# A change to a kernel

A Trainium2 kernel in raw Bass. Each change is traced through the code before it is run; then its result is given, and at the end why.

## The inputs

From the reference program:

~~~python
D_MODEL = 1024
BATCH = 1
SEQ = 256
DEPTH = 2
GRID_W = 64
CTX_LEN = 256
N_MIXERS = 2
N_MAMBA = (DEPTH + 1) // 2
N_HYENA = DEPTH // 2
DEEPNORM_ALPHA = (2 * DEPTH) ** 0.25
DEEPNORM_BETA = (8 * DEPTH) ** -0.25
LN_EPS = 1e-5
RMS_EPS = 1e-5
SSM_INNER = 2 * D_MODEL
SSM_HEAD_DIM = 64
SSM_HEADS = SSM_INNER // SSM_HEAD_DIM
SSM_GROUPS = 4
SSM_STATE = 128
SSM_CHUNK = 128
SSM_CONV = 3
SSM_CONV_DIM = SSM_INNER + 2 * SSM_GROUPS * SSM_STATE
SSM_IN_DIM = SSM_INNER + SSM_CONV_DIM + 2 * SSM_HEADS
HYENA_ORDER = 2
HYENA_SHORT = 3
HYENA_EMB = 33
HYENA_FF = 64
HYENA_INNER_MLPS = 2
HYENA_STEEP_DECAY = 0.3
HYENA_GENTLE_DECAY = 1.5
HYENA_TARGET = 1e-2
HYENA_NORM_EPS = 1e-6
PEER_HEADS = 8
PEER_NKEYS = 128
PEER_EXPERTS = PEER_NKEYS * PEER_NKEYS
PEER_DK = 256
PEER_TOPK = 16
PEER_BLOCK = 128
kernel_name = 'hybrid_ssd_hyena_peer_dit'
~~~

The reference program's inputs, by name, type and shape:

~~~text
x: float32 [1, 256, 1024]
c: float32 [1, 1024]
ctx: float32 [1, 256, 1024]
c_ctx: float32 [1024]
ada_w: float32 [2, 1024, 6144]
ada_b: float32 [2, 6144]
ln_g: float32 [2, 2, 1024]
ln_b: float32 [2, 2, 1024]
m_w_in: float32 [1, 1024, 5184]
m_conv_w: float32 [1, 3, 3, 3072]
m_conv_b: float32 [1, 3072]
m_a_log: float32 [1, 2, 32]
m_dt_bias: float32 [1, 2, 32]
m_d: float32 [1, 32]
m_norm_w: float32 [1, 2048]
m_w_out: float32 [1, 2048, 1024]
h_w_in: float32 [1, 1024, 3072]
h_conv_w: float32 [1, 3, 3072]
h_conv_b: float32 [1, 3072]
h_f_w1: float32 [1, 33, 64]
h_f_b1: float32 [1, 64]
h_f_w2: float32 [1, 2, 64, 64]
h_f_b2: float32 [1, 2, 64]
h_f_w3: float32 [1, 64, 4096]
h_freq: float32 [1, 64]
h_bias: float32 [1, 2, 1024]
h_w_out: float32 [1, 1024, 1024]
p_wq: float32 [2, 1024, 2048]
p_k1: float32 [2, 8, 128, 128]
p_k2: float32 [2, 8, 128, 128]
p_u: float32 [2, 16384, 1024]
p_v: float32 [2, 16384, 1024]
~~~

## The kernel

This version passes the check below. Parts that the changes do not touch are left out, as marked.

~~~python
import math
from contextlib import ExitStack
import concourse.bass as bass
from concourse import mybir
F32 = mybir.dt.float32
F32R = mybir.dt.float32r
U32 = mybir.dt.uint32
ACT = mybir.ActivationFunctionType
ALU = mybir.AluOpType
AX = mybir.AxisListType
P = 128
D = 1024
KD = D // P
# ... lines 14 to 20 left out
INNER = 2 * D
# ... lines 22 to 92 left out
    def use(self, key, bank):
        assert key not in self.where, key
        self.where[key] = (bank, self.count[bank], 0)
        self.count[bank] += 1
# ... lines 97 to 108 left out
class Ring:
# ... lines 110 to 112 left out
    def add(self, block, done):
        self.blocks.append(block)
        self.done.append(done)
# ... lines 116 to 120 left out
        self.sem, self.n = sem, 0
# ... lines 122 to 129 left out
def build_in(nc, A, out, ctx):
    sems = {}
    def sem(name):
        if name not in sems:
            sems[name] = ctx.enter_context(nc.semaphore(name))
        return sems[name]
    def sb(scope, name, shape, dt=F32):
        return scope.enter_context(nc.sbuf_tensor(name, shape, dt))
    spare_row = sb(ctx, "expert_rows_spare", [P, 2 * D])
    cst = sb(ctx, "constants", [P, 7, P])
    vec = sb(ctx, "channel_vectors", [P, V_COLS])
    xres = sb(ctx, "x_residual", [P, TT, D])
    wring = [sb(ctx, f"weight_block{s}", [P, 2048]) for s in range(RING)]
    lnb = sb(ctx, "ln_gain_bias", [P, 2, D])
    gate = [sb(ctx, f"gate{j}", [P, D]) for j in range(2)]
    s_col = sb(ctx, "silu_c_columns", [P, KD, 2])
    silu_and_products = sb(ctx, "silu_c_row_and_products", [P, 2 * D])
    s_row, dotj = (silu_and_products[:, j * D:(j + 1) * D] for j in range(2))
# ... lines 148 to 157 left out
    with ExitStack() as s:
        hT = sb(s, "mixer_input_T", [P, KD, 2 * T])
        bcT = sb(s, "BC_T", [P, 8, T])
        work = sb(s, "conv_work_or_state2", [P, 4096])
# ... lines 162 to 180 left out
                sums_first = sb(q, "sum_rows", [P, 2, 4, P], F32R)
                EM0 = [sb(q, f"decay_times_cb{j}", [P, HPG, P]) for j in range(2)]
                xw = [sb(q, f"x_weighted{j}", [P, INNER]) for j in range(2)]
                S1 = sb(q, "state_ctx", [P, 2, INNER])
        with ExitStack() as x:
            sb(x, "first_x_tokens", [P, 2, INNER])
            dtw_split = sb(x, "dt_weights_split", [P, KD, P], F32R)
        with ExitStack() as x:
            sb(x, "first_x_tokens_", [P, 2, INNER])
            out_w = [sb(x, f"out_weights{j}", [P, 2, D]) for j in range(2)]
            uT = sb(x, "output_input_T", [P, TT, INNER // P, P])
            out_w += [sb(x, f"out_weights{j}", [P, 2, D]) for j in range(2, 6)]
    out_w = [bcT[:, :, :].rearrange("p a b -> p (a b)").rearrange("p (k c) -> p k c", k=2),
             btok[:, :, :].rearrange("p a b -> p (a b)").rearrange("p (k c) -> p k c", k=2)] + [w[:, :, :] for w in out_w]
    wdt = xtok[:, 1, 0:KD * 2 * HEADS].rearrange("p (k c) -> p k c", k=KD)
    dtrow = xtok[0:2 * HEADS, 1, KD * 2 * HEADS:KD * 2 * HEADS + 2 * T]
    dthi, dtlo = (dtw_split[:, :, c:c + 2 * HEADS] for c in (0, 2 * HEADS))
    dtw = lnb[:, :, :].rearrange("p a b -> p (a b)")[:, 0:1536].rearrange("p (n c) -> p n c", n=6)
    weighed = [lnb[:, :, :].rearrange("p a b -> p (a b)"), xw[0][:, :], xw[1][:, :]]
    EM = [EM0, [btok[:, 2 * d:2 * d + 2, :].rearrange("p a b -> p (a b)").rearrange("p (h b) -> p h b", h=HPG) for d in range(2)]]
    cbm = hT[:, 6:8, 0:P]
    minus_sums = hT[:, 6, P:2 * P].rearrange("p (a h) -> p a h", a=4)
    sums_second = sums_later[:, :, 0:2 * P].rearrange("p (d a) (b t) -> p d a b t", d=2, b=2)
    sum_rows = (sums_first[:, :, :, :].rearrange("p d (a b) t -> p d a b t", a=2), sums_second)
    skip = [gate[0][:, j * GW:(j + 1) * GW] for j in range(2)]
    step_floor, log_steps = (hT[:, 6 + j, 0:P] for j in range(2))
    one_or_pair = hT[:, 7, P:2 * P]
    a_twice = lnt[:, 0, 0:2 * P].rearrange("p (n s h) -> p n s h", n=4, s=2)
    sums, sums_rest = lnt[0:2 * HEADS, 0, :], lnt[:, 1, :]
    sums_hi = EM0[0][0:2 * HEADS, 0:4, :].rearrange("p a b -> p (a b)").bitcast(F32R)
    front_rows = [w.rearrange("p (m c) -> p m c", m=2) for w in (xw[0][:, :], xw[1][:, :], xtok[:, 3, :])]
    ones_row = lnt[0:1, 0, 0:P]
# ... lines 213 to 219 stand in the diff
    fw1 = hT[0:HY_EMB, 4, 64:128]
    fw2 = hT[0:HY_FF, 4, 128:256].rearrange("p (j b) -> p j b", j=2)
    feat = hT[0:HY_EMB, 5, 0:T]
    hid = hT[0:HY_FF, 0:4, 0:T]
# ... lines 224 to 229 stand in the diff
        prod = sb(s, "dot_products", [P, D])
        dg = [sb(s, f"weight_diagonal{j}", [P, P]) for j in range(DIAG)]
        sc = sb(s, "scores", [P, PH, TT, 2, NK])
        uv = [spare_row, sb(s, "expert_rows1", [P, 2 * D])]
        selv = sb(s, "selected_scores", [P, PSTEPS, TOPK])
        chosen = sb(s, "chosen_experts", [P, PSTEPS, TOPK], U32)
        gexp = sb(s, "gate_exponentials", [P, PSTEPS, TOPK])
        gates_ = sb(s, "expert_gates", [P, PSTEPS, TOPK])
        topv = sb(s, "top_values", [P, 2, TOPK])
        topi = sb(s, "top_indices", [P, 2, TOPK], U32)
        topf = sb(s, "top_indices_f", [P, 2, TOPK])
        gsum = sb(s, "gate_sums", [P, PSTEPS, 2])
        posr = sb(s, "position_parts", [P, 2, TOPK], U32)
        posf = sb(s, "position_parts_f", [P, 2, TOPK])
        pair = sb(s, "selected_pair", [P, 2, TOPK])
        seli = sb(s, "selected_positions", [P, TOPK], U32)
        half_index = sb(s, "half_row_indices", [P, 8, HALF_ROWS], U32)
        kT = sb(s, "keys_T", [P, NROW, P])
        left = sb(s, "scores_left", [P, 2, NK])
        cand = sb(s, "candidates", [P, TOPK * TOPK])
        cand_left = sb(s, "candidates_left", [P, TOPK * TOPK])
        pick = sb(s, "position_one_hot", [P, 2, TOPK, TOPK])
        dots = sb(s, "expert_dots", [P, PSTEPS, TOPK])
        gel = sb(s, "expert_gelu", [P, PSTEPS, TOPK])
        ew = sb(s, "expert_weights", [P, PSTEPS, TOPK])
        uv += [sb(s, f"expert_rows{j}", [P, 2 * D]) for j in (2, 3)]
        fc = sb(s, "filter_constants", [P, 2 * D])
        last_rows = sb(s, f"expert_rows{UVR - 1}", [P, 2 * D])
        uv += [sb(s, f"expert_rows{j}", [P, 2 * D]) for j in range(4, UVR - 1)] + [last_rows]
    early = sc[:, :, 0, :, :].rearrange("p r a k -> p r (a k)")
    w3 = early[:, 0:2, :]
    delta, rsn = early[:, 4:6, :], early[:, 6:8, :]
# ... lines 262 to 268 left out
    with ExitStack() as s:
# ... lines 270 to 272 left out
        gdiag = sb(s, "gate_diagonals", [P, D])
# ... lines 274 to 276 left out
        vtok = sb(s, "hyena_v_tokens", [P, TT, D])
        ytm = sb(s, "spectrum_tmp", [P, 4, 512])
        Yf = sb(s, "spectrum_product", [P, 4, D])
        sb(s, "filter_gap", [P, 2 * D])
        last = sb(s, f"hyena_weight_block{HYENA_RING - 1}", [P, 2048])
        hring = [sb(s, f"hyena_weight_block{j}", [P, 2048]) for j in range(HYENA_RING - 1)] + [last]
        hyf, hyt = (lnt[:, j, :].rearrange("p (c t) -> p c t", c=2) for j in range(2))
    hv = spare_row[:, :].rearrange("p (k t) -> p k t", k=KD)
    held_rows = (gate[1][:, :], gap[:, 0:D])
    held_gate_rows = [lnb, xres]
    def hyena_u(ct):
        return hx[:, ct, :] if ct < 2 * KD else hv[:, ct - 2 * KD, :]
    hdram = nc.dram_tensor("hidden_scratch", [HY_FF, T], F32).ap()
    def query_half(h):
        return (dotj, gate[2][:, :])[h].rearrange("p (k c) -> p k c", k=4)
    def spectrum(o, i, c):
        if i == 4:
            return gate[2 * o][:, c]
        n = 4 * o + i
        return wring[n // 2][:, (n % 2) * D + c.start:(n % 2) * D + c.stop]
    plan = BankPlan()
    full = [sem(f"bank{b}_full") for b in range(8)]
    read = [sem(f"bank{b}_read") for b in range(8)]
    def plan_peer(l):
        work_, sums = (2, 0) if l else (0, 2)
        for t in range(TT):
            for j in range(2):
                plan.use(("tT", l, t, j), (4, 0)[t] + j)
        for c in range(2):
            plan.use(("q0", l, 0, c), 6 + c)
            plan.use(("sc0", l, 0, c), 2 + c)
        for r in range(1, PH):
            tiled = () if l or r not in BY_TILE else (0,)
            plan.use(("q1", l, 0) if r == 1 else ("q", l, r, *tiled), 3 if r == 1 else work_ + r % 2)
            plan.use(("sc1", l, 0) if r == 1 else ("sc", l, r, *tiled), 6 + r % 2)
# ... lines 312 to 320 stand in the diff
        if l:
            plan.use(("q1", l, 1), 2)
            plan.use(("sc1", l, 1), 3)
        for i in range(4):
            if l == 0 and i % 2 == 0:
                plan.use(("q", l, BY_TILE[i // 2], 1), work_)
                plan.use(("sc", l, BY_TILE[i // 2], 1), work_ + 1)
            plan.use(("ln_row", l, i), work_ + i % 2)
        for t in range(TT):
            for h in range(2):
                plan.use(("tn", l, t, h), 4 + 2 * t + h)
        for j in range(4):
            plan.use(("peer_out", l, j), (sums + j) % 4)
        if l == 0:
            for m in range(PIECES):
                for t in range(TT):
                    for side in range(2):
                        plan.use(("hflt", m, t, side), 4 + side)
                plan.use(("hnorm", m), 4)
                for i in range(5):
                    plan.use(("hspec", m, i), 5 - i % 2)
    for row in range(2):
        for h in range(2):
            plan.use(("c_row", row, h), 4 + 2 * row + h)
    for p in range(FRONT_PARTS):
        plan.use(("ada0", p), 1 + p)
    for n in range(2):
        plan.use(("ada0_columns", n), 4 + n)
    plan.use("dt_rows", 5)
    plan.use("dt", 4)
    for ct in range(XBC_CT):
        plan.use(("xbc", ct), ct % 4)
    for n in range(CTX_CT):
        plan.use(("xT", n), 6 + n % 2)
    plan.use("decay", 4)
    plan.use("sums", 5)
    for d in range(2):
        for g in range(GROUPS):
            plan.use(("S1", d, g), 7 if (d, g) == (0, GROUPS - 1) else g)
        for g in range(GROUPS):
            plan.use(("S2", d, g), 4 + g)
    for c in range(2):
        for g in range(GROUPS):
            first = (c, g) == (0, 0)
            plan.use(("yoff", c, g, 0), 5 if first else 0)
            plan.use(("yoff", c, g, 1), 6 if first else 1)
            plan.use(("cb", c, g), 4 if first else 2)
            for d in range(2):
                plan.use(("seg", c, g, d, 0), (0 if first else 4) + 2 * d)
                plan.use(("seg", c, g, d, 1), (1 if first else 5) + 2 * d)
            plan.use(("ydiag", c, g), 2 if (c, g) == (1, GROUPS - 1) else 3)
    for j in range(8):
        plan.use(("z", j), j % 4 if j else 6)
    for h in range(2):
        plan.use(("gate", 0, 0, h), 4 + h)
    for j in range(3):
# ... lines 377 to 384 stand in the diff
    for t in range(TT):
        for j in range(2):
            plan.use(("hhT", t, j), 2 + 2 * t + j)
    def plan_vtok(o, h):
        for j in (2 * h, 2 * h + 1):
            plan.use(("vtok", o, j), j % 2)
    def plan_vs(o, h):
        for n in (2 * h, 2 * h + 1):
            plan.use(("vs", o, n, 0), 2 + 2 * (n % 2))
            plan.use(("vs", o, n, 1), 3 + 2 * (n % 2))
    def plan_inv(o, h):
        for c in (2 * h, 2 * h + 1):
            plan.use(("inv", o, c), c % 2 + 2 * o * h)
    for i, b in enumerate(HYENA_BLOCKS):
        plan.use(("hu", b), 6 + i % 2)
        if i in (4, 6, 9, 10):
            plan_vtok(*((0, 0), (0, 1), (1, 0), (1, 1))[(4, 6, 9, 10).index(i)])
        if i in (5, 6, 10, 11):
            plan_vs(*((0, 0), (0, 1), (1, 0), (1, 1))[(5, 6, 10, 11).index(i)])
        if i in (7, 8):
            plan_inv(0, i - 7)
        if i == 8:
            for h in range(2):
                plan.use(("gate", 1, 0, h), 2 + h)
    plan_inv(1, 0)
    plan_inv(1, 1)
    for j in range(4):
        plan.use(("hout", j), (6, 7, 0, 1)[j])
    plan_peer(1)
    weight_ring = Ring(wring, [sem(f"weight_block{s}_loaded") for s in range(RING)])
    query_rings = [Ring([w], [sem(f"query_block{b}_loaded")]) for b, w in ((4, late_scores), (5, fc), (6, silu_and_products))]
    hyena_ring = Ring(hring, [sem(f"hyena_weight_block{s}_loaded") for s in range(HYENA_RING)])
    def columns(name, b):
# ... lines 418 to 482 left out
    def wait_full(eng, key, i=0):
        b, n = plan(key, i)
        eng.wait_ge(full[b], n + 1)
        return b
# ... lines 487 to 489 left out
        before = l * ((UNITS - 1 - slot) // UVR + 1)
# ... lines 491 to 518 left out
    def _(sp):
# ... lines 520 to 563 left out
        sp.wait_ge(sem("mixer_input_lo"), KD)
        for dst, src in [
            (fv[:, 0:1], A["h_f_b1"].rearrange("o f -> f o")), (fv[:, 1:2], A["h_f_b2"][0, 0:1, :].rearrange("o f -> f o")),
            (fv[:, 2:3], A["h_f_b2"][0, 1:2, :].rearrange("o f -> f o")), (fv[:, 3:4], A["h_freq"].rearrange("o f -> f o")),
            (fw1, A["h_f_w1"][0]), (fw2, A["h_f_w2"][0].rearrange("j a b -> a j b")), (feat, A["filter_features"]),
        ]:
            sp.dma_start(dst, src).then_inc(sem("filter_network_in"), 16)
        sp.dma_start(one_or_pair, A["scan_constants"][:, 0:P]).then_inc(sem("scan_constants_in"), 16)
        sp.dma_start(sums_rest[2 * HEADS:P, :], A["scan_constants"][2 * HEADS:P, P:]).then_inc(sem("scan_constants_in"), 16)
        sp.dma_start(xres[:], rows("ada_rows0", HELD_GATE_ROWS[1])).then_inc(sem("held_gate_rows1_in"), 16)
        weights(at("ada0_rows", FRONT_ROWS + 2), at("z", 0))
        sp.wait_ge(sem("x_weighted_first_used"), 2)
        sp.dma_start(lnb[:], rows("ada_rows0", HELD_GATE_ROWS[0])).then_inc(sem("held_gate_rows0_in"), 16)
        weights(at("z", 0), at("z", 1))
        wait_full(sp, ("S2", 1, GROUPS - 1))
        for b in (4, 5):
            sp.dma_start(out_w[b], rows("m_out_blocks", b)).then_inc(sem(f"out_weights{b}_in"), 16)
        wait_full(sp, ("yoff", 1, GROUPS - 1, 1))
        for b in (6, 7):
            sp.dma_start(out_w[b], rows("m_out_blocks", b)).then_inc(sem(f"out_weights{b}_in"), 16)
        weights(at("z", 1), at("z", 2) + 1)
        sp.wait_ge(sem("scan_mixed"), 1)
        for b in range(OUT_BLOCKS):
            if b < 4:
                sp.dma_start(out_w[b], rows("m_out_blocks", b)).then_inc(sem(f"out_weights{b}_in"), 16)
            if b + 3 < 8:
                weights(at("z", b + 2) + 1, at("z", b + 3) + 1)
        sp.dma_start(xres[:], A["x"].rearrange("o (t p) d -> p (o t) d", p=P)).then_inc(sem("x_in"), 16)
        sp.wait_ge(sem("sine"), 3)
        sp.dma_start(hdram, hid[:, 0, :]).then_inc(sem("hidden_stored"), 16)
        weights(at("z", 7) + 1, at("ada1_rows", 6))
        def keys(l):
            sp.dma_start(kT[:, :, :], A["p_keys_T"][l].rearrange("p (r k) -> p r k", r=NROW)).then_inc(sem("keys_in"), 16)
# ... lines 597 to 604 stand in the diff
        weights(at(("wq", 0), 3), at(("wq", 0), 3) + 1)
        ln_rows(0, 0)
        wait_read(sp, ("mout", 0))
        sp.wait_ge(sem("hidden_stored"), 16)
        sp.wait_ge(*weight_ring.done[at("ada1_rows", 7)])
        for h in range(2):
            src = columns("wq_blocks0", HALVED)
            sp.dma_start(query_half(h), src[:, 4 * h:4 * h + 4, :]).then_inc(sem("query_halves_in"), 16)
        weights(at(("wq", 0), HALVED + 1), at(("wq", 0), 7) + 1)
        wait_full(sp, ("q", 0, HALVED))
        for side in range(2):
            sp.dma_start(hidden[side * HY_FF:(side + 1) * HY_FF, :], hdram).then_inc(sem("filter_in"), 16)
        ln_row(0)
        def filter_piece(m):
            h, o = divmod(m, 2)
            if m == 0:
                sp.wait_ge(sem("experts_chosen"), PH)
            else:
                wait_full(sp, ("hflt", m - 1, TT - 1, 0))
                wait_full(sp, ("hflt", m - 1, TT - 1, 1))
                sp.wait_ge(sem("lag_decay"), TT * h)
            sp.dma_start(w3, halves(A["filter_weights"][m])).then_inc(sem("filter_weights_in"), 16)
            if o == 0:
                sp.dma_start(delta, A["decay_rates"][h * 512:(h + 1) * 512].partition_broadcast(P).rearrange("p (r c) -> p r c", r=2)).then_inc(sem("decay_rates_in"), 16)
        for m in range(PIECES):
            filter_piece(m)
        n, slot, landed = unit(0, PSTEPS - 1, TOPK - 1)
        sp.wait_ge(uv_loaded[slot], landed)
        values_in(sp, 0, TOPK - 1)
        for j in range(HYENA_RING):
            sp.wait_ge(sem("combined"), n - UVR + 1 + j + 1)
            weights(j, j + 1, hyena_ring)
        phase_end(sp, 1)
# ... lines 638 to 661 left out
    def _(pe):
# ... lines 663 to 676 left out
        def gate_rows(l, j):
            pe.wait_ge(sem("gate_diagonals"), 2 * l + j + 1)
            diagonals = gdiag[:, :] if l else diagonal0[j]
            for h in range(2):
                b = begin(("gate", l, j, h))
                mm(ps[b][:, :], cst[:, C_ONE, :], diagonals[:, h * 512:(h + 1) * 512], start=True, stop=True).then_inc(full[b], 1)
# ... lines 683 to 839 left out
        def normed_transposes(g):
            pe.wait_ge(sem("y_normed"), g + 1)
            for j in (2 * g, 2 * g + 1):
                b = begin(("uT", j))
                for c in range(2):
                    for t in range(TT):
                        last = nc.tensor.transpose(ps[b][:, (2 * c + t) * P:(2 * c + t + 1) * P],
                                                   yv[:, t, (2 * j + c) * P:(2 * j + c + 1) * P], ident)
                last.then_inc(full[b], 1)
        for j in range(8):
            if j:
                for t in range(TT):
                    z_products(j, t, 0, KD)
            if j % 2 and j < 6:
                filter_network(j // 2)
            if j == 2:
                gate_rows(0, 0)
            if j in (4, 6):
                normed_transposes(j // 2 - 2)
        normed_transposes(2)
        out_steps = [(k, h) for k in range(INNER // P) for h in range(2)]
        out_steps_first = out_steps[:-6] + [(k, h) for h in range(2) for k in range(INNER // P - 3, INNER // P)]
        def mixer_out(t, steps):
            for k, h in steps:
                if t == 0 and h == 0:
                    wait_read(pe, ("uT", k // 2))
                    pe.wait_ge(sem(f"out_weights{k // 2}_in"), 16)
                b = begin(("mout", 2 * t + h)) if k == 0 else plan(("mout", 2 * t + h))[0]
                last = mm(ps[b][:, :], uT[:, t, k, :], out_w[k // 2][:, k % 2, h * 512:(h + 1) * 512],
                          start=(k == 0), stop=(k == INNER // P - 1))
                if k == INNER // P - 1:
                    last.then_inc(full[b], 1)
                elif t and k % 2 and h:
# ... lines 873 to 881 stand in the diff
                b = begin(("hhT", t, j))
                for c in range(4):
                    last = nc.tensor.transpose(ps[b][:, c * P:(c + 1) * P], xres[:, t, (4 * j + c) * P:(4 * j + c + 1) * P], ident)
                last.then_inc(full[b], 1)
        def tile_transposes(l, t):
            for j in range(2):
                pe.wait_ge(sem("norm_halves"), 2 * (TT * l + t) + j + 1)
                b = begin(("tT", l, t, j))
                for c in range(4):
                    last = nc.tensor.transpose(ps[b][:, c * P:(c + 1) * P], xres[:, t, (4 * j + c) * P:(4 * j + c + 1) * P], ident)
                last.then_inc(full[b], 1)
        def first_queries(l, t, c, k0, k1):
            w = block_in(pe, place[("wq", l), 0])
            key = ("q0", l, t) if t else ("q0", l, t, c)
            b = begin(key) if (c == 0 or t == 0) and k0 == 0 else plan(key)[0]
            for k in range(k0, k1):
                if c == 0 and k % 4 == 0:
                    wait_read(pe, ("tT", l, t, k // 4))
                last = mm(ps[b][:, c * P:(c + 1) * P], w[:, k * BLK + c * P:k * BLK + (c + 1) * P], tT[:, k, t * P:(t + 1) * P],
                          start=(k == 0), stop=(k == KD - 1))
            if (c == 1 or t == 0) and k1 == KD:
                last.then_inc(full[b], 1)
        def first_half_scores(l, a):
            if a == 0:
                pe.wait_ge(sem("keys_in"), 16 * (l + 1))
            wait_read(pe, ("q0", l, 0, a))
            b = begin(("sc0", l, 0, a))
            mm(ps[b][:, a * P:(a + 1) * P], qT[0][:, a, 0:P], kT[:, PH * a, :], start=True, stop=True).then_inc(full[b], 1)
        def first_scores(l, t):
            wait_read(pe, ("q0", l, t))
            b = begin(("sc0", l, t))
            for a in range(2):
                last = mm(ps[b][:, a * P:(a + 1) * P], qT[0][:, a, t * P:(t + 1) * P], kT[:, PH * a, :], start=True, stop=True)
# ... lines 915 to 935 left out
        def peer(l):
            def queries(r, c, k0, k1):
                if (l, r) == (0, HALVED):
                    pe.wait_ge(sem("query_halves_in"), 32)
# ... lines 940 to 972 left out
            def combine(s_, k):
# ... lines 974 to 978 left out
                for h in range(2):
# ... lines 980 to 982 left out
                    last = mm(ps[b][:, :], dg[n % DIAG][:, :], uv[slot][:, D + h * 512:D + (h + 1) * 512],
# ... lines 984 to 995 left out
                if not second and k in (1, 8):
                    t = k // 8
                    if t == 0:
                        pe.wait_ge(sem("filter_weights_in"), 16 * (m + 1))
                        pe.wait_ge(sem("filter_in"), 48)
                    for side in range(2):
                        b = begin(("hflt", m, t, side))
                        f = slice(side * HY_FF, (side + 1) * HY_FF)
                        mm(ps[b][:, :], hidden[f, t * P:(t + 1) * P], w3[f, :, :], start=True, stop=True).then_inc(full[b], 1)
                elif not second and k == 14:
                    pe.wait_ge(sem("filter_squares"), m + 1)
                    b = begin(("hnorm", m))
                    for j, w in enumerate((FC_WS, FC_W1, FC_WD, FC_W1)):
                        last = mm(ps[b][:, :], fc[:, w:w + P], sqr[:, j, :], start=(j == 0), stop=(j == 3))
                    last.then_inc(full[b], 1)
                elif second and k in (1, 3, 7, 9, 11):
                    i = k // 2 if k < 4 else k // 2 - 1
                    col, step_, side = SPECTRA[i]
                    b = begin(("hspec", m, i))
                    for t in range(TT):
                        last = mm(ps[b][:, :], fc[:, col + t * step_:col + t * step_ + P], sd[:, side, t, :],
                                  start=(t == 0), stop=(t == 1))
                    last.then_inc(full[b], 1)
            if l:
                token_rows(1, 0)
                tile_transposes(l, 1)
            for s_ in range(PSTEPS):
                r = s_ + 2
                if r == PH:
                    token_rows(l, 1)
                late = BY_TILE[r - PH] if l == 0 and 0 <= r - PH < len(BY_TILE) else None
                for k in range(TOPK):
                    if l == 0 and s_ == PSTEPS - 1 and k == 12:
# ... lines 1029 to 1034 stand in the diff
                    chunks = ((4, 6, 8, 10), (2, 5, 8, 11))[l] if s_ == 0 else (0, 1, 2, 3)
                    if l == 0 and r in BY_TILE:
                        if k == chunks[0] or k == chunks[2]:
                            tile_queries(r, 0, int(k == chunks[2]))
                        if k == chunks[-1] + 2:
                            tile_scores(r, 0)
                    elif r < PH and k in chunks:
                        n = chunks.index(k)
                        queries(r, n // 2, 4 * (n % 2), 4 * (n % 2) + 4)
                    elif r < PH and k == chunks[-1] + 2:
                        scores(r)
                    if late and k in (0, 2):
                        tile_queries(late, 1, k // 2)
                    if late and k == 5:
                        tile_scores(late, 1)
                    if l and r == PH and k < 4:
                        second_queries(1, 1, k // 2, 4 * (k % 2), 4 * (k % 2) + 4)
                    if l and r == PH and k == 5:
                        second_scores(1, 1)
                    if s_ == 1 and 6 <= k < 14:
                        first_queries(l, 1, (k - 6) // 4, 2 * ((k - 6) % 4), 2 * ((k - 6) % 4) + 2)
                    if l == 0 and s_ == 2 and 6 <= k < 14:
                        second_queries(l, 1, (k - 6) // 4, 2 * ((k - 6) % 4), 2 * ((k - 6) % 4) + 2)
                    if s_ == 2 and k == 2:
                        first_scores(l, 1)
                    if l == 0 and s_ == 3 and k == 2:
                        second_scores(l, 1)
                    if s_ in (PH - 2, PH - 1) and k == 8:
                        ln_broadcast(s_ - PH + 2)
        def first_head(l, out_, steps):
            out_(1, steps[0:4])
            tile_transposes(l, 0)
            out_(1, steps[4:5])
# ... lines 1068 to 1079 left out
        first_head(0, mixer_out, out_steps)
# ... lines 1081 to 1152 left out
        gate_rows(1, 0)
# ... lines 1154 to 1164 left out
        def hyena_out(t, k0, k1, halves_=(0, 1)):
            for k in range(k0, k1):
# ... lines 1167 to 1169 left out
                for h in halves_:
                    key = ("hout", 2 * t + h)
                    b = begin(key) if k == 0 else plan(key)[0]
                    last = mm(ps[b][:, :], hv[:, k, t * P:(t + 1) * P], w[:, (k % 2) * D + h * 512:(k % 2) * D + (h + 1) * 512],
# ... lines 1174 to 1191 left out
        gate_rows(1, 1)
        peer(1)
    @block.gpsimd
    def _(pool):
        def half_rows(l, k, h, loaded):
            slot = unit(l, PSTEPS - 1, k)[1]
            j = k - TOPK + HALF_ROWS
            pool.indirect_dma_start(uv[slot][:, h * D:(h + 1) * D], None, A[f"p_uv{l}"].rearrange("e (h d) -> (e h) d", h=2),
# ... lines 1200 to 1231 left out
    def _(act):
# ... lines 1233 to 1253 left out
        def gate_copy(l, j):
            for h in range(2):
                copy_out(("gate", l, j, h), gate[j + l * j][:, h * 512:(h + 1) * 512])
# ... lines 1257 to 1375 left out
                last = f(skip[i % 2][:, h * HD:(h + 1) * HD], xtok[:, 2 + c, hh * HD:(hh + 1) * HD], ACT.Copy, scale=dskip[:, hh:hh + 1])
            last.then_inc(sem("skip_terms"), 1)
        def rms_root(g):
            act.wait_ge(sem("rms_mean"), g + 1)
            f(ss[:, 16 + 2 * g:18 + 2 * g], ss[:, 8 + 2 * g:10 + 2 * g], ACT.Sqrt).then_inc(sem("rms_root"), 1)
        def normed(g):
            for j in (2 * g, 2 * g + 1):
                b = wait_full(act, ("uT", j))
                for c in range(2):
                    ct = 2 * j + c
                    last = f(uT[:, :, ct, :], ps[b][:, c * T:(c + 1) * T].rearrange("p (t n) -> p t n", t=TT), ACT.Identity,
                             scale=vec[:, V_NW + ct:V_NW + ct + 1])
                last.then_inc(read[b], 1)
        for j in range(8):
            if j >= 2:
                act.wait_ge(sem("y_gated"), j - 1)
            copy_out(("z", j), zs[j % 2], None, ACT.Silu)
            if j % 2:
                act.wait_ge(sem("y_gated"), j + 1)
                for t in range(TT):
                    n = (j // 2) * TT + t
                    if n >= TT:
                        act.wait_ge(sem("squares_summed"), n - 1)
                    f(lnt[:, t, :], yv[:, t, (j // 2) * GW:(j // 2 + 1) * GW], ACT.Square,
                      accum_out=ss[:, n:n + 1]).then_inc(sem("squares_summed"), 1)
                if j < 6:
                    sine(j // 2)
            if j == 2:
                gate_copy(0, 0)
            if j in (4, 6):
                normed(j // 2 - 2)
            if j in (2, 4, 6):
                rms_root(j // 2 - 1)
# ... lines 1409 to 1415 stand in the diff
        ln_root(0, 0, 0)
        def peer(l):
            def tiled(name, r, t=0):
                return (name, l, r, t) if l == 0 and r in BY_TILE else (name, l, r)
            def copy_tile_queries(r, t):
                copy_out(("q", l, r, t), qT[r % 2][:, :, t * P:(t + 1) * P], lambda b: b[:, 0:2 * P].rearrange("p (a t) -> p a t", a=2))
            def copy_tile_scores(r, t):
                copy_out(("sc", l, r, t), sc[:, r, t, :, :].rearrange("p a k -> p (a k)"), lambda b: b[:, 0:2 * NK])
            def copy_queries(r):
                if r == 2:
                    for a in range(2):
                        wait_full(act, ("sc0", l, 0, a))
                elif r > 2:
                    wait_full(act, ("sc1", l, 0) if r == 3 else tiled("sc", r - 2))
                if r == 4:
                    wait_full(act, ("sc0", l, 1))
                if l == 0 and r == 5:
                    wait_full(act, ("sc1", l, 1))
                if l == 0 and r in BY_TILE:
                    copy_tile_queries(r, 0)
                else:
                    copy_out(("q", l, r), qT[r % 2][:, :, :].rearrange("p a t -> p (a t)"))
            def copy_scores(r):
                if l == 0 and r in BY_TILE:
                    copy_tile_scores(r, 0)
                    return
                copy_out(("sc", l, r), sc[:, r, :, :, :].rearrange("p t a k -> p t (a k)"), lambda b: b[:, :].rearrange("p (t c) -> p t c", t=TT))
            def copy_first_queries(t):
                wait_full(act, tiled("sc", 2))
                copy_out(("q0", l, t), qT[0][:, :, t * P:(t + 1) * P], lambda b: b[:, 0:2 * P].rearrange("p (a t) -> p a t", a=2))
            def copy_first_half(a):
                copy_out(("q0", l, 0, a), qT[0][:, a, 0:P], lambda b: b[:, a * P:(a + 1) * P])
            def copy_first_half_scores(a):
# ... lines 1449 to 1501 left out
                copy_first_half(a)
                if l:
                    copy_first_half_scores(a)
            copy_second_queries(0)
            copy_second_scores(0)
            gate_exp(0)
            if l:
                ln_root(l, 0, 1)
                gate_copy(1, 1)
            for s_ in range(PSTEPS):
                for k, width in turns(s_):
                    gelu(s_, k, width)
                    diagonals(s_, k, width)
                    if l and s_ == PH - 2 and k == 4:
                        copy_second_queries(1)
                    if l and s_ == PH - 2 and k == 6:
                        copy_second_scores(1)
                    if l == 0 and PH - 2 <= s_ < PH and k == 4:
                        wait_full(act, ("sc", l, s_))
                        copy_tile_queries(BY_TILE[s_ - PH + 2], 1)
                    if l == 0 and PH - 2 <= s_ < PH and k == 6:
                        copy_tile_scores(BY_TILE[s_ - PH + 2], 1)
                    if s_ == 2 and k == 4:
                        copy_first_scores(1)
                    if l == 0 and s_ == 3 and k == 4:
                        copy_second_scores(1)
                    if l == 0 and s_ == 0 and k == 2:
                        ln_root(0, 0, 1)
                    if l == 0 and s_ == 0 and k == 4:
                        for j in range(2):
                            modulate_half(1, j)
                    if s_ + 2 < PH and k == (10 + 2 * l if s_ == 0 else 4):
# ... lines 1534 to 1539 stand in the diff
                        copy_second_queries(1)
                    if s_ < PH and k == 10:
                        gate_exp(s_ + 1)
                    if s_ in (PH - 2, PH - 1) and k == 8:
                        for i in (2 * (s_ - PH + 2), 2 * (s_ - PH + 2) + 1):
                            copy_out(("ln_row", l, i), lnb[:, i // 2, (i % 2) * 512:(i % 2 + 1) * 512])
                    if l == 0 and s_ >= PH:
                        m, second = divmod(s_ - PH, 2)
                        if k == 12 and not second:
                            filter_squares(m)
                        if k == 0 and second:
                            if m == 0:
                                ln_root(l, 1, 0)
                            norm_root(m)
                    if l and s_ == PH + 1 and k == 0:
                        ln_root(l, 1, 0)
                if PH - 1 <= s_ < PSTEPS - 2:
                    gate_exp(s_ + 2)
                if l == 0 and s_ in (PH - 1, PH + 3):
                    lag_decay((s_ - PH + 1) // 2)
        def root_table():
            f(small[:, 0, 17:18], small[:, 0, 14:15], ACT.Sqrt)
        peer(0)
        root_table()
        phase_end(act, 1)
        ln_root(0, 1, 1)
        def hyena_block(i):
            n = HYENA_BLOCKS[i]
            b = wait_full(act, ("hu", n))
            for c in range(2):
                ct = 2 * n + c
                f(hyena_u(ct), ps[b][:, c * T:(c + 1) * T], ACT.Identity, scale=vec[:, V_HCW + 24 + ct:V_HCW + 24 + ct + 1],
                  bias=vec[:, V_HCB + ct:V_HCB + ct + 1])
# ... lines 1573 to 1586 left out
        gate_copy(1, 0)
# ... lines 1588 to 1596 left out
    def _(dve):
# ... lines 1598 to 1605 left out
        def modulation_dot(l, m, row=0):
# ... lines 1607 to 1617 left out
            else:
                weights_ = block_in(dve, place[f"ada{l}_rows", b])[:, half_ * D:(half_ + 1) * D]
# ... lines 1620 to 1638 left out
        def gate_diagonal(l, j):
            dve.wait_ge(sem("modulation_rows_used"), ada_dots_done[0])
            diagonals = gdiag[:, :] if l else diagonal0[j]
            if l and j:
                wait_full(dve, ("gate", 1, 0, 1))
# ... lines 1644 to 1932 left out
        def ln_stats(l, j, t, keys):
            if t == 0:
                if l + j == 0:
                    dve.wait_ge(sem("x_in"), 16)
                for h in range(2):
                    wait_read(dve, ("gate", l, j, h))
            gates = gate[j + l * j]
# ... lines 1940 to 1957 left out
        def ln_part(l, h):
            b = wait_full(dve, ("peer_out", l, h))
            c = slice(h * 512, (h + 1) * 512)
            tt(lnt[:, h, :], ps[b][:, :], gate[1 + l][:, c], ALU.mult).then_inc(read[b], 1)
# ... lines 1962 to 1965 left out
            after(step(V.bn_aggr(small[:, 0, 12:14], small[:, 0, 0:12])))
            ts(small[:, 0, 14:15], small[:, 0, 13:14], EPS, None, ALU.add).then_inc(sem("ln_variance"), 1)
        def ln_rows(l, j):
            if j:
                for i in range(4):
                    wait_read(dve, ("ln_row", l, i))
            else:
                dve.wait_ge(sem("ln_rows_in"), 32 * (l + 1))
        def ln_norm(l, j, t):
            dve.wait_ge(sem("ln_root"), TT * (2 * l + j) + t + 1)
            m = step(V.reciprocal(small[:, t, 16:17], small[:, t, 15:16]))
            after(m)
            if j:
                ts(xres[:, t, :], xres[:, t, :], small[:, t, 12:13], small[:, t, 16:17], ALU.subtract, ALU.mult).then_inc(sem("layer_norms_done"), 1)
            else:
                for h in range(2):
                    x = xres[:, t, h * 512:(h + 1) * 512]
                    ts(x, x, small[:, t, 12:13], small[:, t, 16:17], ALU.subtract, ALU.mult).then_inc(sem("norm_halves"), 1)
        def ln_apply(l, j, t):
            ln_rows(l, j)
            n = step(tt(xres[:, t, :], xres[:, t, :], lnb[:, 0, :], ALU.mult))
            after(n)
            tt(xres[:, t, :], xres[:, t, :], lnb[:, 1, :], ALU.add).then_inc(sem("norms_applied"), 1)
            dve.wait_ge(sem("norms_applied"), TT * (2 * l + j) + t + 1)
        def ln_last(t):
            ln_rows(1, 1)
            n = step(stt(xres[:, t, :], xres[:, t, :], small[:, t, 12:13], lnb[:, 0, :], ALU.subtract, ALU.mult))
            dve.wait_ge(sem("ln_root"), TT * 3 + t + 1)
            m = step(V.reciprocal(small[:, t, 16:17], small[:, t, 15:16]))
            after(m)
            for h in range(2):
                c = slice(h * 512, (h + 1) * 512)
                stt(xres[:, t, c], xres[:, t, c], small[:, t, 16:17], lnb[:, 1, c], ALU.mult, ALU.add).then_inc(sem("out_halves"), 1)
# ... lines 1999 to 2004 stand in the diff
        ln_stats(0, 0, 0, [("mout", j) for j in range(4)])
        ln_norm(0, 0, 0)
        def peer(l, keys):
            modulate_tile(("tT", l), tT, l, 1, 0, (0, 1) if l else (0,))
            if l == 0:
                for m in range(2 * KD - LATE_DOTS, 2 * KD):
                    modulation_dot(1, m)
            else:
                for m in range(ADA_TILES - LAST_DOTS, ADA_TILES):
                    modulation_dot(1, m)
                modulation_bias(1, 5)
                gate_diagonal(1, 1)
            def best(val, idx, src, rest, second):
                if not second:
                    n = step(V.max(val[:, 0:8], src))
                    after(n)
                    step(V.max_index(idx[:, 0:8], val[:, 0:8], src))
                    n = step(V.match_replace(rest, val[:, 0:8], src, LOWEST))
                else:
                    n = step(V.max(val[:, 8:16], rest))
                    after(n)
                    n = step(V.max_index(idx[:, 8:16], val[:, 8:16], rest))
                return n
            def choose(s_, piece):
                t, r = divmod(s_, PH)
                if piece == 0:
                    wait_read(dve, (f"sc{r}", l, t) if r <= 1 else ("sc", l, r, t) if l == 0 and r in BY_TILE else ("sc", l, r))
                if piece < 4:
                    a = piece % 2
                    n = best(topv[:, a, :], topi[:, a, :], sc[:, r, t, a, :], left[:, a, :], piece >= 2)
                    after(n)
                elif piece == 4:
                    n = step(V.tensor_copy(topf[:, :, :], topi[:, :, :]))
# ... lines 2038 to 2159 left out
            for s_ in range(PSTEPS):
# ... lines 2161 to 2170 left out
                for k, width in turns(s_):
                    for j in range(width):
# ... lines 2173 to 2176 left out
                        stt(prod[:, :], uv[slot][:, 0:D], 1.0, rows_t, ALU.mult, ALU.mult,
# ... lines 2178 to 2211 left out
                    if s_ == PH and k == 2:
                        for h in range(2):
                            wait_read(dve, ("gate", l, 1, h))
# ... lines 2215 to 2357 left out
def shape_constants(np):
# ... lines 2359 to 2376 left out
    rates = np.abs(np.linspace(math.log(1e-2) / 1.5, math.log(1e-2) / 0.3, D, dtype=f32))
# ... lines 2378 to 2398 left out
def kernel(**inputs):
# ... lines 2400 to 2413 left out
    given["ada_shift"] = np.ascontiguousarray(given["ada_w"][0][:, 0:D].reshape(2, 4, P, 2, 512).transpose(3, 0, 2, 1, 4)).reshape(4, P, 4 * 512)
    given["ada_scale"] = column_blocks(np, given["ada_w"][0][:, D:ADA_FIRST[0] * P])
# ... lines 2416 to 2432 left out
    out = nc.dram_tensor("out_x", (1, T, D), F32, kind="ExternalOutput").ap()
# ... lines 2434 to 2436 left out
~~~

## The check

Each version is built for the chip and then run in the instruction-level simulator with its race detector on. The run must end, and the outputs must be finite and agree with the reference within bounds. A version can fail by a data race, a semaphore race, a deadlock, NaN or inf, wrong values, a read of memory that it has not written, or a refusal by the build. The simulator fills memory that was never written with NaN and refuses most reads of bytes that still belong to an earlier tile.

## Change 1, to the kernel above

~~~diff
--- before.py
+++ after.py
@@ -213,7 +213,7 @@
     front_parts = [gate[p // 2][0:2, (p % 2) * 512:(p % 2) * 512 + (512, 512, 256)[p]] for p in range(FRONT_PARTS)]
     c_rows = [s_row[:, :], work[:, 3072:4096]]
     zs = [work[:, j * 512:(j + 1) * 512] for j in range(2)]
-    diagonal0 = [work[:, (1 + j) * D:(2 + j) * D] for j in range(2)]
+    diagonal0 = [work[:, D:2 * D]]
     cacc = [work[:, j * 1024 + 512:j * 1024 + 1024] for j in range(3)]
     xc = [work[:, 3072 + j * 512:3072 + (j + 1) * 512] for j in range(2)]
     fv = hT[0:HY_FF, 4, 0:8]
@@ -224,6 +224,7 @@
     S2 = work[:, :].rearrange("p (a b) -> p a b", a=2)
     yv = xtok[:, 0:2, :]
     gate.append(sb(ctx, "gate2", [P, D]))
+    diagonal0.append(gate[2][:, :])
     with ExitStack() as s:
         tT = sb(s, "t_T", [P, KD, T])
         qT = [sb(s, f"q_T{j}", [P, 2, T]) for j in range(2)]
@@ -312,9 +313,9 @@
             if l == 0 and r == 3:
                 plan.use(("q1", l, 1), work_ + 1)
                 plan.use(("sc1", l, 1), 7)
-            if l and r == 1:
+            if r == 2 - l:
                 for h in range(2):
-                    plan.use(("gate", 1, 1, h), work_ + h)
+                    plan.use(("gate", l, 1, h), work_ + h)
             if r == 2:
                 plan.use(("q0", l, 1), work_)
                 plan.use(("sc0", l, 1), 6)
@@ -377,8 +378,6 @@
         plan.use(("hid", j), 7)
     for j in range(8):
         plan.use(("uT", j), 4 + j % 4 if j < 6 else j - 2)
-    for h in range(2):
-        plan.use(("gate", 0, 1, h), 2 + h)
     for j in range(4):
         plan.use(("mout", j), (6, 7, 0, 1)[j])
     plan_peer(0)
@@ -597,8 +596,6 @@
         wait_full(sp, ("uT", 7))
         keys(0)
         weights(at("ada1_rows", 6), at(("wq", 0), 2) + 1)
-        for h in range(2):
-            wait_full(sp, ("gate", 0, 1, h))
         weights(0, 1, query_rings[0])
         wait_full(sp, ("mout", 1))
         sp.dma_start(fc[:, 0:FC_COLS], A["filter_constants"]).then_inc(sem("filter_in"), 16)
@@ -873,9 +870,7 @@
                     last.then_inc(sem("out_weights_used"), 1)
         mixer_out(0, out_steps_first[0:12])
         normed_transposes(3)
-        mixer_out(0, out_steps_first[12:26])
-        gate_rows(0, 1)
-        mixer_out(0, out_steps_first[26:])
+        mixer_out(0, out_steps_first[12:])
         def hyena_transposes(t):
             pe.wait_ge(sem("layer_norms_done"), t + 1)
             for j in range(2):
@@ -1029,6 +1024,8 @@
                         hyena_transposes(0)
                     if l == 0 and s_ == 0 and k == 4:
                         tile_transposes(0, 1)
+                    if l == 0 and s_ == 0 and k == 14:
+                        gate_rows(0, 1)
                     combine(s_, k)
                     if l == 0 and s_ >= PH:
                         filter_products((s_ - PH) // 2, s_ % 2, k)
@@ -1409,7 +1406,6 @@
         normed(2)
         rms_root(3)
         normed(3)
-        gate_copy(0, 1)
         def ln_root(l, j, t):
             act.wait_ge(sem("ln_variance"), TT * (2 * l + j) + t + 1)
             f(small[:, t, 15:16], small[:, t, 14:15], ACT.Sqrt).then_inc(sem("ln_root"), 1)
@@ -1534,6 +1530,8 @@
                         copy_queries(s_ + 2)
                     if s_ + 2 < PH and k == (12 + 2 * l if s_ == 0 else 6):
                         copy_scores(s_ + 2)
+                    if l == 0 and s_ == 0 and k == 14:
+                        gate_copy(0, 1)
                     if s_ == 1 and k == 14:
                         copy_first_queries(1)
                     if l == 0 and s_ == 2 and k == 14:
@@ -1999,6 +1997,7 @@
         for m in range(5 * KD, 6 * KD):
             modulation_dot(0, m)
         modulation_bias(0, 5)
+        dve.wait_ge(sem("hidden_stored"), 16)
         gate_diagonal(0, 1)
         for m in range(KD, 2 * KD - LATE_DOTS):
             modulation_dot(1, m)
~~~

### Trace

1. The hunks in order.
   - `diagonal0` shrinks to `[work[:, D:2 * D]]`. Entry 1 was `work[:, 2D:3D]`.
   - `diagonal0.append(gate[2][:, :])` puts entry 1 in the 4 KiB buffer `gate2`.
   - In `plan_peer`, `("gate", l, 1, h)` is now planned at `r == 2 - l`: r=2 for l=0, r=1 for l=1. For l=0 `work_` is 0, so banks 0 and 1.
   - The old plan of `("gate", 0, 1, h)` on banks 2 and 3 goes.
   - SP loses `wait_full(sp, ("gate", 0, 1, h))` before `weights(0, 1, query_rings[0])`.
   - PE loses `gate_rows(0, 1)` between two parts of `mixer_out`.
   - PE gains `gate_rows(0, 1)` in peer(0) at s_=0, k=14.
   - ACT loses `gate_copy(0, 1)` after `normed(3)`.
   - ACT gains it at s_=0, k=14.
   - DVE gains `dve.wait_ge(sem("hidden_stored"), 16)` before `gate_diagonal(0, 1)`.

2. Bytes under `gate2`. It is allocated after the first scope closes, and that scope began with `hT`, [P, 8, 512] floats. If the allocator works as a stack, `gate2` covers `hT[:, 0:2, :]`. Does anything still live there when DVE writes the diagonal? `hid = hT[0:HY_FF, 0:4, 0:T]` lies there, and `hid[:, 0, :]` is stored to `hdram` with `hidden_stored` +16. The new wait covers that DMA's read. It also covers the earlier layers, because the store waits `sem("sine")` at 3. `z_products` may read the other columns of `hT` for k=0 and 1 until z 7. DVE's gating of z 7, which would follow those reads, is in lines left out, so this point stays unjudged.

3. Could the new DVE wait hang? `hidden_stored` comes from the SP store after `sine` 3. `sine(j // 2)` runs on ACT at j=1, 3, 5, and SP's `x_in` load is issued just before the store. Neither depends on `gate_diagonal(0, 1)` in the printed lines. PE no longer needs the diagonal inside `mixer_out`, so the wait adds no printed cycle.

4. Banks of the moved product, l=0. The plan order on bank 0 is: q(2) (0 + 2%2 = 0), then gate h=0, then `("q0", 0, 1)`. On bank 1, gate h=1 comes before q(3).
   - PE order in s_=0: tile_queries(2, 0, c) at k=4 and 8, tile_scores(2, 0) at k=12, `gate_rows` at k=14.
   - In s_=1: tile_queries(3, 0, c) from k=0 and first_queries(0, 1) from k=6.
   - This agrees with the plan. `hyena` products are planned after `plan_peer(0)`.

   ACT runs copy_queries(2) at k=10, copy_scores(2) at k=12 and copies the gate at k=14, the same order. For l=1, `r == 1` is what it was. The body of `turns` is left out, so whether k=14 is one of its values for s_=0 cannot be confirmed; `12 + 2 * l` uses 14 at s_=0 for l=1.

5. The removed SP wait guarded `late_scores` against the old diagonal, presumably in `work`. Entry 1 is no longer there. Entry 0 is read by `gate_rows(0, 0)` at j=2, ahead of uT 7 on PE, and `wait_full(sp, ("uT", 7))` remains. MATMULs complete in program order by the Trainium skill's TensorE page, so that read is covered.

6. `gate_copy(0, 1)` writes `gate[1]`, now later. Its reader is DVE, which waits for it at `s_ == PH and k == 2`, through `wait_read(dve, ("gate", l, 1, h))`. The reader is much later, so the copy arrives first and the wait holds.

7. Who else uses `gate[2]` between the DVE write and the PE read? `query_half` answers: `(dotj, gate[2][:, :])[h]`. Half h=1 of the `wq_blocks0` block HALVED is loaded by SP into exactly `gate[2]`, all 1024 columns.
   The lines before it on SP are `wait_read(sp, ("mout", 0))`, `sp.wait_ge(sem("hidden_stored"), 16)` and `sp.wait_ge(*weight_ring.done[at("ada1_rows", 7)])`. Then come two DMAs, +16 each on `query_halves_in`.

8. Is this DMA held until PE has read the diagonal? `("mout", 0)` is released by its reader, evidently `ln_stats(0, 0, 0, [("mout", j) ...])` on DVE. That comes after `gate_diagonal(0, 1)` in DVE's program and before peer(0). So the DMA follows the DVE write. Its other waits concern the hidden store and a modulation block.
   The new PE read is in peer(0) at s_=0, k=14, after `tile_transposes(0, 0)`, tile_queries(2, 0, c), and fourteen turns of combine. None of SP's three waits counts `("gate", 0, 1, h)`. The only waits that named that key on SP were the two removed, and they were the sort that would have placed a PE read before later SP loads.
   Could the preceding SP commands hold it? `weights(at(("wq", 0), 3), ...)` waits for an older slot of the weight ring. The explicit wait on `ada1_rows` 7 suggests the recycled blocks are modulation rows. Block 3 itself is needed for r=3 at s_=1, k=0. The body of `weights` and that of `ln_rows` are left out, but nothing printed in them refers to the gate product.

9. Does PE order its read the other way, after the DMA? `pe.wait_ge(sem("query_halves_in"), 32)` stands in `queries` for `(l, r) == (0, HALVED)`. Blocks 0 to 2 and then 3 are loaded by `weights` before the halves, and afterwards `HALVED + 1` to 7. So HALVED is at least 4, and queries(HALVED) runs at s_ = HALVED - 2, no earlier than s_=2. At s_=0, k=14 PE has made no wait on `query_halves_in`. `gate_rows` itself waits only `gate_diagonals` at 2 (2*0 + 1 + 1) and its bank.

10. So the DMA write and PE's matmul read of `gate[2]` have no order either way. In time the DMA is issued once `mout` 0 is read and the modulation block is done, well ahead of s_=0, k=14. The likely effect is that `gate_rows(0, 1)` multiplies ones by query weights, giving a wrong gate in `gate[1]`. The matmul is legal, so nothing else intervenes before the detector sees the pair.

11. Other uses of `gate[2]`: `spectrum` at i=4, o=1 and the l=1 gates come after the queries of l=0, and gain no new neighbour.

12. Ranking. The overlap on `gate[2]` in steps 7 to 10 is present on every schedule: the SP load carries no wait for the PE read, and PE has none for the load. Wrong values would be its consequence, but the unordered pair comes first. No deadlock follows from the printed plan. The forecast is a data race between the `query_half(1)` DMA write and the `gate_rows(0, 1)` read.

Verdict before the run: it fails with a data race (chance of passing: 4 in 100).

### Result

The version failed with a data race.

~~~text
RaceCondition: Single-core race (core 0)
READ(gate2) without proper synchronization with prior op WRITE(gate2) that updates query_halves_in to 32, but this READ only waited on query_halves_in >= 0. The prior op is SDMA packets on HWDGE queue of SP (qSPDynamicHW) engines 0,1,2,3,4,5,6,7,8,9,10,11,12,13,14,15 (#94 on engine 0).
Prior Instruction I-205 :  SP DMACopy out=[dt.float32@gate2_set:[[1024, 128], [1, 1024]]] in=[dt.float32@in_wq_blocks0_set+1311744:[[2048, 128], [1, 1024]]] queue=qSPDynamicHW mode=Copy oob_is_err=True cce_op=AluOpType.bypass single_packet=False ant_dge_precooked=True  update:S[query_halves_in]+=16
Current Instruction I-2017 :  PE Matmult wait:S[bank0_read]>=20 out=[dt.float32@bank_set:[[4096, 128], [1, 512]]] in=[dt.float32@gate2_set:[[1024, 128], [1, 512]], dt.float32@constants_set+640:[[896, 128], [1, 128]]] start_tensor_calc=True stop_tensor_calc=True tile_size=(128, 128) tile_position=(0, 0)  update:S[bank0_full]++1
~~~

## Trying a fix

Step 10 found this: `I-205` is SP's second query-half load into `gate2`, `I-2017` is PE's `gate_rows(0, 1)` read, with `query_halves_in` >= 0. SP must count both gate products before loading; making PE wait for the load would only fix the wrong order.

~~~diff
--- before.py
+++ after.py
@@ -605,4 +605,6 @@
         sp.wait_ge(sem("hidden_stored"), 16)
         sp.wait_ge(*weight_ring.done[at("ada1_rows", 7)])
+        for h in range(2):
+            wait_full(sp, ("gate", 0, 1, h))
         for h in range(2):
             src = columns("wq_blocks0", HALVED)
~~~

Each `full` increment follows its matmul's read, so both loads now come after the diagonal's last use. PE needs the halves only at `queries(HALVED)`, in a later step than `gate_rows(0, 1)`. The main risk is a deadlock: the later `weights` call may carry a modulation block that DVE needs before k=14 of step 0, in left-out lines. A hidden conflict at the moved `gate_copy` is less likely. Chance of passing: 80 in 100.

The patched version passed the check.

The run confirms that the two waits order the load after the read, and no deadlock showed; it was not run on a chip. The patch cures the fault with more order than needed. Against "SP must count both gate products", bank 1's count alone covers both reads, since matmuls complete in order. Half 0 goes to `dotj` and needs no wait: waiting only at h=1 would keep its overlap. The deadlock risk was a guess at left-out lines.

## Why change 1 failed

The full completion count orders a DMA's data, by the Trainium skill's DMA page, but only a wait on the issuing side, direct or through other waits, holds back a DMA's write until another engine has made its read. Before the change the diagonal lay in `work`, and PE read it inside `mixer_out`. A chip would likely be harmed: nothing printed holds the load until the matmul, so the product would likely use query weights (not run).

The trace in hindsight. Step 7 decided it by quoting `query_half`, and steps 8 to 10 showed that neither side waits for the other. The message's source offset, 1311744 = 5 × 262144 + 1024, narrows step 9's "HALVED is at least 4" to 5, likely, as `columns` is left out; `queries(HALVED)` then runs at s_=3.

Left-out lines carry parts of steps 2 (`hT` reads by the `z` products), 4 (`turns`), 5 ("presumably in `work`") and 8 (the reader of `mout` 0, `weights`). The failing run settles the step 8 doubt, since no unseen wait ordered the pair. The patched version keeps the diagonal in `gate[2]` and the copy at k=14, and it passed, which answers the doubts of steps 2 and 4 for this check.

To carry over. When a change moves a tile into an existing buffer or delays its reader, list every alias of that buffer, helper functions such as `query_half` included, and check that the next writer is ordered after the last read, directly or through other waits.
